# A change to a kernel

A Trainium2 kernel in Tile for eight cores. Each change is traced through the code before it is run; then its result is given, and at the end why.

## The inputs

From the reference program:

~~~python
D_MODEL = 1024
BATCH = 1
SEQ = 256
DEPTH = 2
GRID_W = 64
CTX_LEN = 256
BLOCK_Q = 128
RET_CHUNK = 128
ROPE_THETA = 10000.0
EPS = 1e-6
RET_HEADS = 8
RET_HEAD_DIM = 64
GQA_HEADS = 8
GQA_KV_HEADS = 2
GQA_HEAD_DIM = 64
GQA_GROUP = GQA_HEADS // GQA_KV_HEADS
MLA_HEADS = 8
MLA_Q_RANK = 384
MLA_KV_RANK = 256
MLA_NOPE = 64
MLA_ROPE = 32
MLA_V = 64
FFN_DIM = 2816
N_EXPERTS = 8
TOP_K = 2
EXPERT_DIM = 3584
RET_W = RET_HEADS * RET_HEAD_DIM
GQA_QW = GQA_HEADS * GQA_HEAD_DIM
GQA_KW = GQA_KV_HEADS * GQA_HEAD_DIM
L0_WIDTHS = (RET_W, RET_W, RET_W, RET_W, GQA_QW, GQA_KW, GQA_KW)
L0_IN = sum(L0_WIDTHS)
L0_SPLITS = tuple(int(v) for v in np.cumsum(L0_WIDTHS)[:-1])
L1_WIDTHS = (MLA_Q_RANK, MLA_KV_RANK, MLA_ROPE)
L1_IN = sum(L1_WIDTHS)
L1_SPLITS = tuple(int(v) for v in np.cumsum(L1_WIDTHS)[:-1])
kernel_name = "hybrid_retention_gqa_mla_moe_dit"
~~~

The reference program's inputs, by name, type and shape, before any split over the cores:

~~~text
x: bfloat16 [1, 256, 1024]
c: bfloat16 [1, 1024]
ctx: bfloat16 [1, 256, 1024]
c_ctx: bfloat16 [1024]
l0_ada_w: bfloat16 [1024, 6144]
l0_ada_b: bfloat16 [6144]
l0_norm1_g: bfloat16 [1024]
l0_norm2_g: bfloat16 [1024]
l0_w_in: bfloat16 [1024, 2816]
l0_ret_log_decay: bfloat16 [2, 8]
l0_q_norm_g: bfloat16 [64]
l0_k_norm_g: bfloat16 [64]
l0_w_out: bfloat16 [1024, 1024]
l0_ffn_w1: bfloat16 [1024, 2816]
l0_ffn_w3: bfloat16 [1024, 2816]
l0_ffn_w2: bfloat16 [2816, 1024]
l1_ada_w: bfloat16 [1024, 6144]
l1_ada_b: bfloat16 [6144]
l1_norm1_g: bfloat16 [1024]
l1_norm2_g: bfloat16 [1024]
l1_w_in: bfloat16 [1024, 672]
l1_q_lora_g: bfloat16 [384]
l1_kv_lora_g: bfloat16 [256]
l1_w_uq: bfloat16 [384, 768]
l1_w_ukv: bfloat16 [256, 1024]
l1_q_nope_g: bfloat16 [64]
l1_q_rope_g: bfloat16 [32]
l1_k_nope_g: bfloat16 [64]
l1_k_rope_g: bfloat16 [32]
l1_w_out: bfloat16 [512, 1024]
l1_router: bfloat16 [1024, 8]
l1_exp_w1: bfloat16 [8, 1024, 3584]
l1_exp_w3: bfloat16 [8, 1024, 3584]
l1_exp_w2: bfloat16 [8, 3584, 1024]
~~~

## The kernel

This version passes the check below. Parts that the changes do not touch are left out, as marked.

~~~python
import numpy as np
import concourse.bass as bass
from concourse import mybir
BF = mybir.dt.bfloat16
F32 = mybir.dt.float32
ACT = mybir.ActivationFunctionType
ALU = mybir.AluOpType
AX = mybir.AxisListType
GROUPS = [list(range(8))]
EPS = 1e-6
NE = 8
AXES = ("core_a", "core_b", "hbm")
DBG = None
def input_shard_spec():
    a = AXES
    return {
        "x": (None, a, None),
        "ctx": (None, a, None),
        "c": (None, a),
        "c_ctx": (a,),
        "l0_ada_w": (a, None),
        "l1_ada_w": (a, None),
# ... lines 23 to 29 left out
def rope_tables(rot_dim):
    n = 256
    row = np.repeat(np.arange(4), 64).astype(np.float32)
    col = np.tile(np.arange(64), 4).astype(np.float32)
    ad = rot_dim // 2
    inv = (10000.0 ** (-np.arange(0, ad, 2, dtype=np.float32) / ad)).astype(np.float32)
    ang = np.concatenate([row[:, None] * inv, col[:, None] * inv], axis=-1)
    return (np.repeat(np.cos(ang), 2, axis=1).astype(np.float32),
            np.repeat(np.sin(ang), 2, axis=1).astype(np.float32))
def kernel(tc, ins, outs):
    nc = tc.nc
    V, S, G, T, SP = nc.vector, nc.scalar, nc.gpsimd, nc.tensor, nc.sync
# ... lines 42 to 47 left out
    ENG = [mybir.EngineType.PE, mybir.EngineType.Activation, mybir.EngineType.DVE]
    pid = SP.partition_id()
    with tc.sbuf_pool(name="sb", bufs=1) as P, \
         tc.psum_pool(name="ps", bufs=1) as PS, \
         tc.manual_schedule(engines={mybir.EngineType.SP}):
        END = {"cc": 0, "xtok": 0, "vst": 0, "lgst": 0, "ada0": 1, "ada1": 1, "wqk": 1, "wtk": 1, "lg": 1, "grow": 1, "tcb": 1, "tsb": 1,
# ... lines 54 to 62 left out
        CAP = 207 * 1024
        st = [0]
        placed = []
        ESTART = [3, 3, 3, 4, 5, 6, 7.1, 7.2]
        ESLOT = [0, 1, 2, 3, 4, 5, 0, 1]
        EBYTES = 7168 + 7168 + 8192
        for e in range(NE):
            placed.append((CAP - EBYTES * (ESLOT[e] + 1), EBYTES, ESTART[e], 7 + 0.1 * e))
        def sb(shape, dt, name, end=None):
            n = 2 if dt == BF else 4
            for x in shape[1:]:
                n *= x
            n = (n + 31) // 32 * 32
            a, b = st[0], END.get(name, 8) if end is None else end
            busy = sorted((o, m) for o, m, c, d in placed if c <= b and a <= d)
            if b <= 2:
                off = CAP - n
                for o, m in sorted(busy, key=lambda t: -(t[0] + t[1])):
                    if o < off + n and off < o + m:
                        off = o - n
                off = off // 32 * 32
            else:
                off = 0
                for o, m in busy:
                    if o < off + n and off < o + m:
                        off = o + m
            if not (0 <= off and off + n <= CAP): print("FAIL", name, n, a, b, [x for x in sorted(placed) if x[2] <= b and a <= x[3]])
            assert 0 <= off and off + n <= CAP, (name, off, n)
            placed.append((off, n, a, b))
            return P.tile(shape, dt, name=name, tag=name, offset=off)
        nt_ = [0]
        def tmp(shape, dt, name):
            nt_[0] += 1
            return sb(shape, dt, f"{name}_{nt_[0]}", end=st[0])
        bcount = [0]
        brange = [0, 8]
        def bank(dt=F32, at=None, n=1):
            if at is None:
                at = brange[0] + bcount[0] % (brange[1] - brange[0])
                bcount[0] += 1
            return PS.tile([128, n * (512 if dt == F32 else 1024)], dt, name=f"bank{at}", tag=f"bank{at}_{n}", offset=2048 * at)
        def dbg(name, ap):
            if DBG is not None:
                d = nc.dram_tensor("dbg_" + name, list(ap.shape), ap.dtype)
                nc.gpsimd.dma_start(out=d[:], in_=ap)
                DBG.append("dbg_" + name)
        def after(tile_elem, src_elem, eng=None):
            (eng or G).tensor_copy(tile_elem, src_elem)
        cc = sb([128, 2], BF, "cc")
        SP.dma_start(out=cc[:, 0:1], in_=ins["c"][0].unsqueeze(1))
        S.dma_start(out=cc[:, 1:2], in_=ins["c_ctx"][:].unsqueeze(1))
        ada0 = sb([128, 6144], BF, "ada0")
        SP.dma_start(out=ada0[:, 0:2048], in_=ins["l0_ada_w"][:, 0:2048])
        xtok = sb([64, 1024], BF, "xtok")
        SP.dma_start(out=xtok[0:32, :], in_=ins["x"][0])
        SP.dma_start(out=xtok[32:64, :], in_=ins["ctx"][0])
# ... lines 119 to 123 left out
        SP.dma_start(out=vst[0:48, :], in_=ins["l0_ada_b"].rearrange("(a p) -> a p", p=128))
        SP.dma_start(out=vst[48:96, :], in_=ins["l1_ada_b"].rearrange("(a p) -> a p", p=128))
# ... lines 126 to 128 left out
        SP.dma_start(out=lgst[0:3, :], in_=ins["l1_q_lora_g"].rearrange("(a p) -> a p", p=128))
        SP.dma_start(out=lgst[3:5, :], in_=ins["l1_kv_lora_g"].rearrange("(a p) -> a p", p=128))
# ... lines 131 to 138 left out
        goff = {}
        def head_loads(dep):
            after(wqk[0:1, 0, 0:1], dep)
            win = ins["l0_w_in"].rearrange("(k p) n -> p k n", p=128)
            kvg = pid // 4
            SP.dma_start(out=wqk[:, :, 0:64], in_=win[:, :, bass.ds(pid * 64, 64)])
            SP.dma_start(out=wqk[:, :, 64:128], in_=win[:, :, bass.ds(pid * 64 + 512, 64)])
            SP.dma_start(out=wtk[:, :, 128:192], in_=win[:, :, bass.ds(pid * 64 + 2048, 64)])
            SP.dma_start(out=wtk[:, :, 192:256], in_=win[:, :, bass.ds(kvg * 64 + 2560, 64)])
            SP.dma_start(out=wtk[:, :, 256:320], in_=win[:, :, bass.ds(kvg * 64 + 2688, 64)])
            SP.dma_start(out=wtk[:, :, 0:64], in_=win[:, :, bass.ds(pid * 64 + 1024, 64)])
            SP.dma_start(out=wtk[:, :, 64:128], in_=win[:, :, bass.ds(pid * 64 + 1536, 64)])
        def late_loads():
            SP.dma_start(out=ada0[:, 2048:6144], in_=ins["l0_ada_w"][:, 2048:6144])
            o = 0
            for k, n in (("l0_q_norm_g", 64), ("l0_k_norm_g", 64), ("l1_q_nope_g", 64), ("l1_k_nope_g", 64),
                         ("l1_q_rope_g", 32), ("l1_k_rope_g", 32)):
                SP.dma_start(out=grow[:, o:o + n], in_=ins[k][:].unsqueeze(0).broadcast_to([128, n]))
                goff[k] = o
                o += n
            SP.dma_start(out=tcb[:], in_=cosb[:].rearrange("(t p) n -> p t n", p=128))
            SP.dma_start(out=tsb[:], in_=sinb[:].rearrange("(t p) n -> p t n", p=128))
        idf = sb([128, 128], F32, "idf")
        G.memset(idf[:], 1.0)
        G.affine_select(out=idf[:], in_=idf[:], pattern=[[-1, 128]], compare_op=ALU.is_equal, fill=0.0,
                        base=0, channel_multiplier=1)
# ... lines 165 to 171 left out
        G.affine_select(out=triU[:], in_=one1[:], pattern=[[1, 128]], compare_op=ALU.is_gt, fill=0.0, base=0, channel_multiplier=-1)
        triE = sb([8, 3, 8], BF, "triE")
        G.affine_select(out=triE[:, 0:2, :], in_=one1[0:8, 0:16].rearrange("p (a e) -> p a e", a=2), pattern=[[0, 2], [1, 8]],
                        compare_op=ALU.is_gt, fill=0.0, base=0, channel_multiplier=-1)
        G.affine_select(out=triE[:, 2, :], in_=one1[0:8, 0:8], pattern=[[1, 8]],
                        compare_op=ALU.is_equal, fill=0.0, base=0, channel_multiplier=-1)
# ... lines 178 to 181 left out
        I32 = mybir.dt.int32
        def rsqrt(dst, src):
            shp = list(src.shape)
            yi = tmp(shp, I32, "yi")
            V.tensor_scalar(yi[:], src.bitcast(I32), -0.5, float(0x5f375a86), op0=ALU.mult, op1=ALU.add)
            y = yi[:].bitcast(F32)
            t = tmp(shp, F32, "yt")
            for i in range(2):
                V.tensor_tensor(out=t[:], in0=y, in1=y, op=ALU.mult)
                V.scalar_tensor_tensor(t[:], t[:], -0.5, src, op0=ALU.mult, op1=ALU.mult)
                V.scalar_tensor_tensor(dst if i == 1 else y, t[:], 1.5, y, op0=ALU.add, op1=ALU.mult)
# ... lines 193 to 200 left out
        sc = sb([128, 2, 2], BF, "sc")
        V.tensor_copy(sc[:, 0, :], scf[:])
        V.tensor_tensor(out=sc[:, 1, :], in0=scf[:], in1=sc[:, 0, :], op=ALU.subtract)
# ... lines 204 to 211 left out
        def ada_part(rhs, psum, w, j0, j1):
            for j in range(j0, j1):
                T.matmul(psum[:, 4 * (j - j0):4 * (j - j0) + 4], lhsT=w[:, j * 128:(j + 1) * 128],
                         rhs=rhs[:].rearrange("p z t -> p (z t)"), start=True, stop=True)
        def allgather(dst, src, pattern):
            with tc.collective(replica_groups=GROUPS, shared_outs=[dst], sems=1) as cc_:
                (recv,) = cc_.sems
                n = cc_.remote_dma_broadcast_einops(dst, src, remote_sem=recv, repeat=pattern)
                cc_.wait_inc(recv, n, acquire=[dst])
        def alltoall(dst, src, pattern):
            with tc.collective(replica_groups=GROUPS, shared_outs=[dst], sems=1) as cc_:
                (recv,) = cc_.sems
                n = cc_.remote_dma_broadcast_einops(dst, src, remote_sem=recv, rearrange=pattern)
                cc_.wait_inc(recv, n, acquire=[dst])
        def warm_pe(n, src, at):
            wz = tmp([128, 128], BF, "wz")
            G.memset(wz[:], 0.0)
            after(wz[0:1, 0:1], src)
            pb = bank(at=at)
            for _ in range(n):
                T.matmul(pb[:], lhsT=wz[:], rhs=zer[:], start=True, stop=True)
        mod = [sb([128, 48, 2], F32, "mod0"), sb([128, 48, 2], F32, "mod1")]
        W = {}
        def weight_loads(dep):
            wo0 = sb([128, 8, 1024], BF, "wo0")
            after(wo0[0:1, 0, 0:1], dep)
            wo_v = ins["l0_w_out"]
            SP.dma_start(out=wo0[0:64, :, :], in_=wo_v[0:512, :].rearrange("(r p) n -> p r n", p=64))
            SP.dma_start(out=wo0[64:128, :, :], in_=wo_v[512:1024, :].rearrange("(r p) n -> p r n", p=64))
            fw13 = sb([128, 2, 8, 352], BF, "fw13")
            fw1, fw3 = fw13[:, 0], fw13[:, 1]
            SP.dma_start(out=fw1, in_=ins["l0_ffn_w1"].rearrange("(k p) n -> p k n", p=128))
            SP.dma_start(out=fw3, in_=ins["l0_ffn_w3"].rearrange("(k p) n -> p k n", p=128))
            fw2 = sb([128, 3, 1024], BF, "fw2")
            SP.dma_start(out=fw2[:, 0:2, :], in_=ins["l0_ffn_w2"][0:256, :].rearrange("(k p) n -> p k n", p=128))
            SP.dma_start(out=fw2[0:96, 2, :], in_=ins["l0_ffn_w2"][256:352, :])
            wi1 = sb([128, 8, 672], BF, "wi1")
            SP.dma_start(out=wi1[:], in_=ins["l1_w_in"].rearrange("(k p) n -> p k n", p=128))
            wuq = sb([128, 3, 96], BF, "wuq")
            SP.dma_start(out=wuq[:], in_=ins["l1_w_uq"].rearrange("(k p) n -> p k n", p=128)[:, :, bass.ds(pid * 96, 96)])
            wukv = sb([128, 2, 128], BF, "wukv")
            SP.dma_start(out=wukv[:], in_=ins["l1_w_ukv"].rearrange("(k p) n -> p k n", p=128)[:, :, bass.ds(pid * 128, 128)])
            SP.dma_start(out=tmm[:], in_=csm[:].rearrange("(t p) n -> p t n", p=128))
            SP.dma_start(out=tkr[0:32, :], in_=csm[bass.ds(pid * 32, 32), :])
            SP.dma_start(out=rtr[:], in_=ins["l1_router"].rearrange("(k p) e -> p k e", p=128))
            W.update(wo0=wo0, fw1=fw1, fw3=fw3, fw2=fw2, wi1=wi1, wuq=wuq, wukv=wukv)
        def ada_exchange(parts, tag, rhs, fin=True):
            ncol = sum(2 * (p[3] - p[2]) for p in parts)
            pa = sb([128, ncol], F32, "pa" + tag)
            off = 0
            for ip, (l, w, j0, j1) in enumerate(parts):
                pb = bank(at=None if fin else 5 + ip)
                n = 2 * (j1 - j0)
                ada_part(rhs if fin else rhs[ip], pb, w, j0, j1)
                V.tensor_reduce(pa[:, off:off + n].rearrange("p (j t) -> p j t", t=2),
                                pb[:, 0:2 * n].rearrange("p (j z t) -> p j t z", z=2, t=2), axis=AX.X, op=ALU.add)
                off += n
            pg = sb([128, 8, ncol], F32, "pg" + tag)
            W["pg" + tag] = pg
            if tag == "a":
                head_loads(pa[0:1, 0:1])
            allgather(pg[:], pa[:], "R p f -> S p R f")
            def finish():
                sm = sb([128, ncol], F32, "sm" + tag)
                V.tensor_reduce(sm[:], pg[:].rearrange("p r f -> p f r"), axis=AX.X, op=ALU.add)
                off = 0
                for (l, w, j0, j1) in parts:
                    n = j1 - j0
                    V.tensor_tensor(out=mod[l][:, j0:j1, :], in0=sm[:, off:off + 2 * n].rearrange("p (j t) -> p j t", t=2),
                                    in1=vt[:, 48 * l + j0:48 * l + j1].unsqueeze(2).broadcast_to([128, n, 2]), op=ALU.add)
                    off += 2 * n
            if not fin:
                return finish
            finish()
        ada_exchange([(0, ada0, 0, 16)], "a", sc)
        gsc = [[sb([128, 8, 2], F32, f"gsc{l}{i}") for i in range(2)] for l in range(2)]
        def mk_gain(l, i):
            j = 8 + 24 * i
            V.scalar_tensor_tensor(gsc[l][i][:], mod[l][:, j:j + 8, :], 1.0,
                                   vt[:, 96 + 16 * l + 8 * i:104 + 16 * l + 8 * i].unsqueeze(2).broadcast_to([128, 8, 2]),
                                   op0=ALU.add, op1=ALU.mult)
# ... lines 293 to 297 left out
        V.tensor_copy(xT[:], px[:, 0:512].rearrange("p (k t) -> p k t", t=64))
        def split(hi, lo, src):
            S.copy(hi, src)
            V.tensor_tensor(out=lo, in0=src, in1=hi, op=ALU.subtract)
        def norm_mod(dst, src, l, i, nt, tg, gain_first=True, pm=None):
            if pm is None:
                sq = tmp([128, 8, nt], BF, "sq" + tg)
# ... lines 305 to 318 left out
            else:
                v4 = lambda a: a
                bc = lambda a: a[:, :, 0:1].broadcast_to([128, 8, 32])
            rb = r[:].unsqueeze(1).broadcast_to([128, 8, nt])
            if gain_first:
                G.tensor_tensor(out=v4(xg[:]), in0=v4(src), in1=bc(g0), op=ALU.mult)
                V.tensor_tensor(out=xg[:], in0=xg[:], in1=rb, op=ALU.mult)
            else:
                V.tensor_tensor(out=xg[:], in0=src, in1=rb, op=ALU.mult)
                V.tensor_tensor(out=v4(xg[:]), in0=v4(xg[:]), in1=bc(g0), op=ALU.mult)
            V.tensor_tensor(out=v4(dst), in0=v4(xg[:]), in1=bc(s0), op=ALU.add)
        def residual(dst, psum, prev, gate, nt, sq, pm, k0, k1, kb=0):
            d, p, g = dst[:, k0:k1, :], psum[:, nt * (k0 - kb):nt * (k1 - kb)], gate[:, k0:k1]
            if nt == 64:
                V.tensor_tensor(out=d.rearrange("p k (a t) -> p k a t", a=2), in0=p.rearrange("p (k a t) -> p k a t", a=2, t=32), in1=g, op=ALU.mult)
            else:
                V.tensor_tensor(out=d, in0=p.rearrange("p (k t) -> p k t", t=nt), in1=g, op=ALU.mult)
            V.tensor_tensor(out=d, in0=d, in1=prev[:, k0:k1, :], op=ALU.add)
            S.activation(sq[:, k0:k1, :], d, ACT.Square)
            if pm is not None:
                for k in range(k0, k1):
                    T.matmul(pm[:, 0:nt], lhsT=onesd[:], rhs=sq[:, k, :], start=(k == 0), stop=(k == 7))
        hf = sb([128, 8, 64], F32, "hf")
        h1 = sb([128, 2, 8, 64], BF, "h1")
        norm_mod(hf[:], xT[:], 0, 0, 64, "a", False)
        dbg("h1", hf[:])
        split(h1[:, 0], h1[:, 1], hf[:])
        ada1 = sb([128, 6144], BF, "ada1")
        hA = sb([128, 2, 8, 2, 8, 32], BF, "hA")
        with tc.collective(replica_groups=GROUPS, shared_outs=[hA[:]], sems=4) as cc_:
            for a in range(2):
                for z in range(2):
                    n = cc_.remote_dma_broadcast_einops(hA[:, z, :, a], h1[:, z, :, 32 * a:32 * a + 32], remote_sem=cc_.sems[2 * z + a],
                                                        repeat="R p k t -> S p k R t")
            after(ada0[0:1, 2048:2049], h1[0:1, 1, 7, 63:64])
            late_loads()
            after(ada1[0:1, 0:1], h1[0:1, 1, 7, 63:64])
            SP.dma_start(out=ada1[:], in_=ins["l1_ada_w"][:])
            for a in range(2):
                for z in range(2):
                    cc_.wait_inc(cc_.sems[2 * z + a], n, acquire=[hA[:, z, :, a]])
        st[0] = 1
        sc2 = sb([128, 2, 2], BF, "sc2", end=1)
        after(sc2[0:1, 0, 0:1], hA[0:1, 1, 0, 0, 0, 0:1])
        G.tensor_copy(sc2[:], sc[:])
        ada_exchange([(0, ada0, 16, 48)], "b", sc2)
        weight_loads(W["pgb"][0:1, 0, 0:1])
        wo0, fw1, fw3, fw2, wi1, wuq, wukv = (W[k] for k in ("wo0", "fw1", "fw3", "fw2", "wi1", "wuq", "wukv"))
        mk_gain(0, 1)
        lgf = sb([128, 2], F32, "lgf")
        V.tensor_copy(lgf[:], lg[:])
        dist = sb([128, 2, 256], F32, "dist")
        after(dist[0:1, 0, 0:1], h1[0:1, 1, 7, 63:64])
        G.iota(dist[:], pattern=[[-128, 2], [1, 256]], base=0, channel_multiplier=-1,
               allow_small_or_imprecise_dtypes=True)
        dA = sb([128, 2, 256], F32, "dA")
        dB = sb([128, 2, 256], F32, "dB")
        t1 = sb([128, 2, 256], F32, "dt1")
        t2 = sb([128, 2, 256], F32, "dt2")
        lg256 = sb([128, 2], F32, "lg256")
        V.tensor_scalar(lg256[:], lgf[:], 256.0, None, op0=ALU.mult)
        lgn1 = sb([128, 1], F32, "lgn1")
        V.tensor_scalar(lgn1[:], lgf[:, 1:2], -1.0, None, op0=ALU.mult)
        V.tensor_scalar(t1[:], dist[:], 0.0, None, op0=ALU.max)
        S.activation(t1[:], t1[:], ACT.Exp, scale=lgf[:, 0:1])
        V.scalar_tensor_tensor(dA[:], dist[:], 0.0, t1[:], op0=ALU.is_ge, op1=ALU.mult)
        V.tensor_scalar(t2[:], dist[:], -1.0, 0.0, op0=ALU.mult, op1=ALU.max)
        S.activation(t2[:], t2[:], ACT.Exp, scale=lgf[:, 1:2])
        V.scalar_tensor_tensor(t2[:], dist[:], 0.0, t2[:], op0=ALU.is_le, op1=ALU.mult)
        V.tensor_tensor(out=dA[:], in0=dA[:], in1=t2[:], op=ALU.add)
        V.tensor_scalar(dA[:], dA[:], 0.125, None, op0=ALU.mult)
        S.activation(t1[:], dist[:], ACT.Exp, scale=lgf[:, 0:1], bias=lg256[:, 0:1])
        S.activation(t2[:], dist[:], ACT.Exp, scale=lgn1[:], bias=lg256[:, 1:2])
        V.tensor_tensor(out=dB[:], in0=t1[:], in1=t2[:], op=ALU.add)
        V.tensor_scalar(dB[:], dB[:], 0.125, None, op0=ALU.mult)
        tC = sb([128, 4, 2, 64], F32, "tC")
        tS = sb([128, 2, 2, 64], F32, "tS")
# ... lines 396 to 398 left out
        for z in range(2):
            gz = growf[:, 64 * z:64 * z + 64].unsqueeze(1).broadcast_to([128, 2, 64])
            V.tensor_tensor(out=tC[:, 0:2, z, :], in0=tcb[:], in1=gz, op=ALU.mult)
            V.tensor_tensor(out=tS[:, 0:2, z, :], in0=tsb[:], in1=gz, op=ALU.mult)
            V.tensor_copy(tC[:, 2:4, z, :], gz)
        def tok_lhs(hall, z, k, i):
            return hall[:, z, k].rearrange("p a r t -> p (a r t)")[:, 128 * i:128 * i + 128]
        ZK = [(z, k) for z in range(2) for k in range(8)]
        rqT = sb([64, 512], F32, "rqT")
        rkT = sb([64, 512], F32, "rkT")
        tok = sb([128, 4, 320], F32, "tok")
        qs = sb([128, 8], F32, "qs")
        qr = sb([128, 8], F32, "qr")
# ... lines 412 to 414 left out
        rp = sb([128, 4, 2, 64], F32, "rp", end=1)
        aqT = sb([64, 512], F32, "aqT")
        akT = sb([64, 512], F32, "akT")
        pq = bank(at=7)
        ev1 = lambda a, e: a.rearrange("p z (d e) -> p z d e", e=2)[:, :, :, e]
        def scale_rows(i0, i1):
            c = slice(2 * i0, 2 * i1)
            V.tensor_scalar(qs[:, c], qs[:, c], EPS, None, op0=ALU.add)
            rsqrt(qr[:, c], qs[:, c])
            V.tensor_tensor(out=aqk[:, i0:i1], in0=rp[:, i0:i1],
                            in1=qr[:, c].rearrange("p (i z) -> p i z", z=2).unsqueeze(3).broadcast_to([128, i1 - i0, 2, 64]), op=ALU.mult)
            for i in range(i0, i1):
                T.transpose(pq[:, i * 128:(i + 1) * 128], aqk[:, i].rearrange("p z d -> p (z d)"), idf[:])
            t = slice(128 * i0, 128 * i1)
            V.tensor_copy(aqT[:, t], pq[0:64, t])
            S.copy(akT[:, t], pq[64:128, t])
        for i in range(4):
            pt = bank(at=i)
            for n, (z, k) in enumerate(ZK):
                T.matmul(pt[:, 0:320], lhsT=tok_lhs(hA, z, k, i), rhs=wtk[:, k, :], start=(n == 0), stop=(n == 15))
            V.tensor_copy(tok[:, i, :], pt[:, 0:320])
            jq = tmp([128, 64], F32, "jq")
            for z in range(2):
                S.activation(jq[:], pt[:, 128 + 64 * z:192 + 64 * z], ACT.Square, scale=0.125, accum_out=qs[:, 2 * i + z:2 * i + z + 1])
            qk = tok[:, i, 128:256].rearrange("p (z d) -> p z d", z=2)
            if i < 2:
                G.tensor_tensor(out=qb[:, i], in0=qk, in1=tS[:, i], op=ALU.mult)
                G.tensor_tensor(out=qn[:, i], in0=qk, in1=tC[:, i], op=ALU.mult)
                G.tensor_tensor(out=ev1(rp[:, i], 0), in0=ev1(qn[:, i], 0), in1=ev1(qb[:, i], 1), op=ALU.subtract)
                G.tensor_tensor(out=ev1(rp[:, i], 1), in0=ev1(qn[:, i], 1), in1=ev1(qb[:, i], 0), op=ALU.add)
            else:
                G.tensor_tensor(out=rp[:, i], in0=qk, in1=tC[:, i], op=ALU.mult)
            if i == 2:
                scale_rows(0, 3)
        pqk = bank(at=4)
        for i, (z, k) in enumerate(ZK):
            T.matmul(pqk[:], lhsT=wqk[:, k, :], rhs=hA[:, z, k].rearrange("p a r t -> p (a r t)"), start=(i == 0), stop=(i == 15))
        scale_rows(3, 4)
        V.tensor_copy(rqT[:], pqk[0:64, :])
        S.copy(rkT[:], pqk[64:128, :])
        rv = tok[:, :, 0:64]
        av = tok[:, :, 256:320]
        sg = sb([128, 4, 64], F32, "sg")
        S.activation(sg[:], tok[:, :, 64:128], ACT.Tanh, scale=0.5)
        V.scalar_tensor_tensor(sg[:], sg[:], 1.0, tok[:, :, 64:128], op0=ALU.add, op1=ALU.mult)
        brange[:] = [0, 7]
        warm_pe(5, tok[0:1, 3, 0:1], 7)
        sdx = sb([128, 2, 256], F32, "sdx")
        sdc = sb([128, 2, 512], F32, "sdc")
        pA = bank()
        for m in range(2):
            T.matmul(pA[:, 256 * m:256 * m + 256], lhsT=rkT[:, 128 * m:128 * m + 128], rhs=rqT[:, 0:256], start=True, stop=True)
        V.tensor_tensor(out=sdx[:].rearrange("p m n -> p (m n)"), in0=pA[:], in1=dA[:].rearrange("p m n -> p (m n)"), op=ALU.mult)
        for m in range(2):
            pB = bank()
            T.matmul(pB[:], lhsT=rkT[:, 256 + 128 * m:384 + 128 * m], rhs=rqT[:], start=True, stop=True)
            V.tensor_tensor(out=sdc[:, m, 0:256], in0=pB[:, 0:256], in1=dB[:, m, :], op=ALU.mult)
            V.tensor_tensor(out=sdc[:, m, 256:512], in0=pB[:, 256:512], in1=dA[:, m, :], op=ALU.mult)
        warm_pe(3, sdx[0:1, 0, 0:1], 7)
        po = bank()
        for i in range(4):
            blocks = []
            if i < 2:
                blocks += [(sdx[:, m, 128 * i:128 * i + 128], rv[:, m, :]) for m in range(2)]
            blocks += [(sdc[:, m, 128 * i:128 * i + 128], rv[:, 2 + m, :]) for m in range(2)]
            for b, (l, r) in enumerate(blocks):
                T.matmul(po[:, 64 * i:64 * i + 64], lhsT=l, rhs=r, start=(b == 0), stop=(b == len(blocks) - 1))
        cat = sb([128, 4, 128], F32, "cat")
        st6 = sb([128, 4, 6], F32, "st6")
        mv = sb([128, 4, 2], F32, "mv")
        for i in range(4):
            V.bn_stats(st6[:, i, :], po[:, 64 * i:64 * i + 64])
            V.bn_aggr(mv[:, i, :], st6[:, i, :])
        warm_pe(3, mv[0:1, 0, 0:1], 7)
        gv = sb([128, 4], F32, "gv")
        V.tensor_scalar(gv[:], mv[:, :, 1], EPS, None, op0=ALU.add)
        grs = sb([128, 4], F32, "grs")
        rsqrt(grs[:], gv[:])
        V.tensor_scalar(grs[:], grs[:], 0.5, None, op0=ALU.mult)
        on = sb([128, 4, 64], F32, "on")
        for i in range(4):
            V.tensor_scalar(on[:, i, :], po[:, 64 * i:64 * i + 64], mv[:, i, 0:1], grs[:, i:i + 1], op0=ALU.subtract, op1=ALU.mult)
        V.tensor_tensor(out=cat[:, :, 0:64], in0=on[:], in1=sg[:], op=ALU.mult)
        def attend(qT, kT, vtile, nq, keys, oname, dt):
            pms, nms = [], sb([128, nq], F32, oname + "nm")
            prob = sb([128, nq, 512], dt, oname + "p")
            sums = sb([128, nq], F32, oname + "s")
            for i in range(nq):
                lo, hi = keys(i)
                pS = bank()
                T.matmul(pS[:, 0:128 * (hi - lo)], lhsT=qT(i), rhs=kT[:, 128 * lo:128 * hi], start=True, stop=True)
                V.tensor_reduce(nms[:, i:i + 1], pS[:, 0:128 * (hi - lo)], axis=AX.X, op=ALU.max, negate=True)
                S.activation(prob[:, i, 0:128 * (hi - lo)], pS[:, 0:128 * (hi - lo)], ACT.Exp, bias=nms[:, i:i + 1],
                             accum_out=sums[:, i:i + 1])
                if nq == 4:
                    warm_pe(2, sums[0:1, i:i + 1], 7)
            rs = sb([128, nq], F32, oname + "r")
            V.reciprocal(rs[:], sums[:])
            pO = bank()
            for i in range(nq):
                lo, hi = keys(i)
                n = hi - lo
                pT = bank(dt)
                for m in range(n):
                    T.transpose(pT[:, 128 * m:128 * m + 128], prob[:, i, 128 * m:128 * m + 128], ident[:] if dt == BF else idf[:])
                pTs = tmp([128, 512], dt, oname + "pt")
                if i % 2 == 0:
                    V.tensor_copy(pTs[:, 0:128 * n], pT[:, 0:128 * n])
                else:
                    S.copy(pTs[:, 0:128 * n], pT[:, 0:128 * n])
                if nq == 4:
                    warm_pe(2, pTs[0:1, 0:1], 7)
                for m in range(n):
                    T.matmul(pO[:, 64 * i:64 * i + 64], lhsT=pTs[:, 128 * m:128 * m + 128], rhs=vtile[:, lo + m, :],
                             start=(m == 0), stop=(m == n - 1))
            return pO, rs
        pO, rs = attend(lambda i: aqT[:, 128 * i:128 * i + 128], akT, av, 4, lambda i: (0, 4) if i < 2 else (2, 4), "ga", F32)
        V.tensor_tensor(out=cat[:, :, 64:128], in0=pO[:, 0:256].rearrange("p (i d) -> p i d", d=64),
                        in1=rs[:].unsqueeze(2).broadcast_to([128, 4, 64]), op=ALU.mult)
        dbg("cat", cat[:])
        pc = bank()
        for i in range(4):
            T.transpose(pc[:, 128 * i:128 * i + 128], cat[:, i, :], idf[:])
        oS = sb([128, 2, 8, 2, 32], BF, "oS")
        for a in range(2):
            split(oS[:, 0, :, a, :], oS[:, 1, :, a, :], pc[:, 256 * a:256 * a + 256].rearrange("p (s t) -> p s t", t=32))
        oR = sb([128, 2, 8, 64], BF, "oR")
        alltoall(oR[:], oS[:].rearrange("p z s a t -> p z s (a t)"), "R p z S f -> S p z R f")
        brange[:] = [0, 8]
        EW = []
        def load_expert(dep):
            e = len(EW)
            o = CAP - EBYTES * (ESLOT[e] + 1)
            w1 = P.tile([128, 8, 448], BF, name=f"ew1_{e}", tag=f"ew1_{e}", offset=o)
            w3 = P.tile([128, 8, 448], BF, name=f"ew3_{e}", tag=f"ew3_{e}", offset=o + 7168)
            w2 = P.tile([128, 4, 1024], BF, name=f"ew2_{e}", tag=f"ew2_{e}", offset=o + 14336)
            EW.append((w1, w3, w2))
            if dep is not None:
                after(w1[0:1, 0, 0:1], dep)
            SP.dma_start(out=w1[:], in_=ins["l1_exp_w1"][e].rearrange("(k p) n -> p k n", p=128))
            SP.dma_start(out=w3[:], in_=ins["l1_exp_w3"][e].rearrange("(k p) n -> p k n", p=128))
            SP.dma_start(out=w2[:, 0:3, :], in_=ins["l1_exp_w2"][e][0:384, :].rearrange("(k p) n -> p k n", p=128))
            SP.dma_start(out=w2[:, 3, :], in_=ins["l1_exp_w2"][e][320:448, :])
        st[0] = 2
        def gate_bc(l, j, nt):
            g = mod[l][:, 8 * j:8 * j + 8, :]
            if nt == 64:
                return g.unsqueeze(3).broadcast_to([128, 8, 2, 32])
            return g[:, :, 0:1].broadcast_to([128, 8, 32])
        v4 = lambda a: a.rearrange("p k (a t) -> p k a t", a=2)
        x1 = sb([128, 8, 64], F32, "x1")
        sq1 = sb([128, 8, 64], BF, "sq1", end=2)
        h2 = sb([128, 2, 8, 64], BF, "h2")
        hf2 = sb([128, 8, 64], F32, "hf2")
        s2f = sb([128, 2, 8, 2], BF, "s2f", end=2)
        S.copy(s2f[:, 0], mod[0][:, 24:32, :])
        G.tensor_tensor(out=s2f[:, 1], in0=mod[0][:, 24:32, :], in1=s2f[:, 0], op=ALU.subtract)
        ps2 = bank(at=3)
        FT = ((0, 128), (128, 128), (256, 96))
        sc3 = sb([128, 2, 2], BF, "sc3", end=2)
        after(sc3[0:1, 0, 0:1], cat[0:1, 3, 127:128])
        G.tensor_copy(sc3[:], sc[:])
        with tc.manual_schedule(engines={mybir.EngineType.SP, mybir.EngineType.PE, mybir.EngineType.DVE, mybir.EngineType.Activation}):
            fin_c = ada_exchange([(1, ada1, 0, 48)], "c", [sc3], fin=False)
            fin_c()
            mk_gain(1, 0)
            mk_gain(1, 1)
            s3 = sb([128, 2, 8, 2], BF, "s3", end=2)
            S.copy(s3[:, 0], mod[1][:, 0:8, :])
            G.tensor_tensor(out=s3[:, 1], in0=mod[1][:, 0:8, :], in1=s3[:, 0], op=ALU.subtract)
            pw = [bank(at=0), bank(at=1)]
            pm2 = bank(at=4)
            for j in range(8):
# ... lines 588 to 696 left out
        def piece_sum(p):
            pz = bank(at=p)
            for r in range(8):
                for z in range(2):
                    T.matmul(pz[:, 0:128], lhsT=ident[:], rhs=fr[p][:, r, z].rearrange("p k t -> p (k t)"),
                             start=(r == 0 and z == 0), stop=(r == 7 and z == 1))
            k = slice(2 * p, 2 * p + 2)
            gb = gsc[1][0][:, k, :].unsqueeze(3).broadcast_to([128, 2, 2, 32])
            residual(x2, pz, x1, gate_bc(0, 5, 64), 64, sq2, None, 2 * p, 2 * p + 2, 2 * p)
            V.tensor_tensor(out=v4(xg2[:, k]), in0=v4(x2[:, k]), in1=gb, op=ALU.mult)
            split(h3[:, 0, k, :], h3[:, 1, k, :], xg2[:, k])
        def piece_front(p):
            for k in (2 * p, 2 * p + 1):
                for z in range(2):
                    T.matmul(pl1[0:64, 0:384], lhsT=h3[:, z, k, :], rhs=wi1[:, k, 0:384], start=(k == 0 and z == 0), stop=(k == 7 and z == 1))
                    T.matmul(pl2[0:64, 0:288], lhsT=h3[:, z, k, :], rhs=wi1[:, k, 384:672], start=(k == 0 and z == 0), stop=(k == 7 and z == 1))
        with tc.manual_schedule(engines={mybir.EngineType.SP, mybir.EngineType.PE}):
# ... lines 714 to 728 left out
        load_expert(fr[3][0:1, 0, 0, 0, 0:1])
        after(wo1[0:1, 0, 0:1], fr[3][0:1, 0, 0, 0, 0:1])
        SP.dma_start(out=wo1[:], in_=ins["l1_w_out"].rearrange("(r p) n -> p r n", p=128))
        with tc.manual_schedule(engines={mybir.EngineType.SP, mybir.EngineType.PE, mybir.EngineType.DVE, mybir.EngineType.Activation}):
# ... lines 733 to 737 left out
            s4b = sb([128, 8, 32], F32, "s4b", end=4)
            after(s4b[0:1, 0, 0:1], r3[0:1, 0:1])
            G.tensor_copy(s4b[:], mod[1][:, 24:32, 0:1].broadcast_to([128, 8, 32]))
            psr = bank(at=3)
            for k in range(8):
                T.matmul(psr[0:32, 0:8], lhsT=s4b[:, k, :], rhs=rtf[:, k, :], start=(k == 0), stop=(k == 7))
            ps4 = [bank(at=h) for h in range(2)]
            for k in range(8):
                T.transpose(ps4[k // 4][0:32, 128 * (k % 4):128 * (k % 4) + 128], s4b[:, k, :], idf[:])
            lss = sb([64, 3], F32, "lss")
            junk = sb([64, 384], BF, "junk")
            S.activation(junk[:, 0:384], u3[:, 0:384], ACT.Square, scale=384.0 ** -0.5, accum_out=lss[:, 0:1])
            S.activation(junk[:, 0:256], u3[:, 384:640], ACT.Square, scale=256.0 ** -0.5, accum_out=lss[:, 1:2])
            S.activation(junk[:, 0:32], u3[:, 640:672], ACT.Square, scale=32.0 ** -0.5, accum_out=lss[:, 2:3])
            V.tensor_scalar(lss[:], lss[:], EPS, None, op0=ALU.add)
            lr = sb([64, 3], F32, "lr")
            rsqrt(lr[:], lss[:])
            lat = sb([64, 768], F32, "lat")
            V.memset(lat[:, 640:768], 0.0)
# ... lines 757 to 759 left out
            kS = sb([64, 32], F32, "kS")
            V.memset(tkr[32:64, 0:32], 1.0)
            V.memset(tkr[32:64, 32:64], 0.0)
            gkr = growf[0:64, goff["l1_k_rope_g"]:goff["l1_k_rope_g"] + 32]
            V.tensor_tensor(out=kC[:], in0=tkr[:, 0:32], in1=gkr, op=ALU.mult)
            V.tensor_tensor(out=kS[:], in0=tkr[:, 32:64], in1=gkr, op=ALU.mult)
            krn = sb([64, 2, 32], F32, "krn")
            V.scalar_tensor_tensor(krn[:, 0, :], u3[:, 640:672], lr[:, 2:3], kC[:], op0=ALU.mult, op1=ALU.mult)
            V.scalar_tensor_tensor(krn[:, 1, :], u3[:, 640:672], lr[:, 2:3], kS[:], op0=ALU.mult, op1=ALU.mult)
            ev = lambda a, e: a.rearrange("p (d e) -> p d e", e=2)[:, :, e]
            V.tensor_tensor(out=ev(lat[:, 704:736], 0), in0=ev(krn[:, 0, :], 0), in1=ev(krn[:, 1, :], 1), op=ALU.subtract)
            V.tensor_tensor(out=ev(lat[:, 704:736], 1), in0=ev(krn[:, 0, :], 1), in1=ev(krn[:, 1, :], 0), op=ALU.add)
            pt6 = bank()
            for k in range(6):
                T.transpose(pt6[:, 64 * k:64 * k + 64], lat[:, 128 * k:128 * k + 128], idf[0:64, 0:64])
            latf = sb([128, 6, 64], F32, "latf")
            lq = sb([128, 2, 3, 32], BF, "lq", end=5)
            lkv = sb([128, 2, 2, 64], BF, "lkv", end=5)
            lkr = sb([96, 2, 64], BF, "lkr", end=5)
            gl = lambda k0, k1, n: lgn[:, k0:k1].unsqueeze(2).broadcast_to([128, k1 - k0, n])
            p3v = lambda k0, k1: pt6[:, 64 * k0:64 * k1].rearrange("p (k t) -> p k t", t=64)
            V.tensor_tensor(out=latf[:, 3:5, :], in0=p3v(3, 5), in1=gl(3, 5, 64), op=ALU.mult)
            split(lkv[:, 0], lkv[:, 1], latf[:, 3:5, :])
            V.tensor_tensor(out=latf[:, 0:3, 0:32], in0=p3v(0, 3)[:, :, 0:32], in1=gl(0, 3, 32), op=ALU.mult)
            split(lq[:, 0], lq[:, 1], latf[:, 0:3, 0:32])
            split(lkr[64:96, 0], lkr[64:96, 1], pt6[64:96, 320:384])
            sRb = sb([32, 8], F32, "sRb", end=6)
            V.tensor_copy(sRb[:], psr[0:32, 0:8])
            s4r = sb([32, 1024], F32, "s4r", end=6)
            for h in range(2):
                S.copy(s4r[:, 512 * h:512 * h + 512], ps4[h][0:32, :])
        lA = sb([128, 2, 2, 2, 8, 32], BF, "lA")
        lQ = sb([128, 2, 3, 8, 32], BF, "lQ", end=5)
        lK = sb([96, 2, 2, 8, 32], BF, "lK", end=5)
        with tc.collective(replica_groups=GROUPS, shared_outs=[lA[:], lQ[:], lK[:]], sems=4) as cc_:
            for z in range(2):
                n = cc_.remote_dma_broadcast_einops(lA[:, z], lkv[:, z].rearrange("p k (a t) -> p k a t", a=2), remote_sem=cc_.sems[z],
# ... lines 797 to 807 left out
        load_expert(lA[0:1, 0, 0, 0, 0, 0:1])
        fl = lambda a: a.rearrange("p a r t -> p (a r t)")
        pkv = bank()
        for i in range(4):
            for z in range(2):
                for k in range(2):
                    T.matmul(pkv[:, 128 * i:128 * i + 128], lhsT=fl(lA[:, z, k])[:, 128 * i:128 * i + 128], rhs=wukv[:, k, :],
                             start=(k == 0 and z == 0), stop=(k == 1 and z == 1))
        pq1 = bank()
# ... lines 817 to 821 left out
        nq = sb([128, 6, 64], F32, "nq")
# ... lines 823 to 830 left out
        V.tensor_tensor(out=nsq[:], in0=nq[:], in1=nq[:], op=ALU.mult)
        rsq = sb([128, 2, 32], F32, "rsq")
        V.tensor_tensor(out=rsq[:], in0=qro[:], in1=qro[:], op=ALU.mult)
# ... lines 834 to 852 left out
        V.tensor_tensor(out=nq[:], in0=nq[:], in1=nr[:, 0:6].unsqueeze(2).broadcast_to([128, 6, 64]), op=ALU.mult)
        qcat = sb([128, 2, 96], F32, "qcat")
        kn = sb([128, 4, 64], F32, "kn")
        V.tensor_tensor(out=qcat[:, :, 0:64], in0=nq[:, 0:2, :], in1=gN[:, 0:2, :], op=ALU.mult)
        V.tensor_tensor(out=kn[:], in0=nq[:, 2:6, :], in1=gN[:, 2:6, :], op=ALU.mult)
        V.tensor_tensor(out=qro[:], in0=qro[:], in1=nr[:, 6:8].unsqueeze(2).broadcast_to([128, 2, 32]), op=ALU.mult)
        qrs = sb([128, 2, 32], F32, "qrs")
        V.tensor_tensor(out=qrs[:], in0=qro[:], in1=qS[:], op=ALU.mult)
        V.tensor_tensor(out=qro[:], in0=qro[:], in1=qC[:], op=ALU.mult)
        e2 = lambda a, e: a.rearrange("p i (d e) -> p i d e", e=2)[:, :, :, e]
        V.tensor_tensor(out=e2(qcat[:, :, 64:96], 0), in0=e2(qro[:], 0), in1=e2(qrs[:], 1), op=ALU.subtract)
        V.tensor_tensor(out=e2(qcat[:, :, 64:96], 1), in0=e2(qro[:], 1), in1=e2(qrs[:], 0), op=ALU.add)
# ... lines 865 to 874 left out
        G.tensor_tensor(out=mkT[64:96, :], in0=fl(lK[64:96, 0]), in1=fl(lK[64:96, 1]), op=ALU.add)
        pO1, rs1 = attend(lambda i: mqT[:, 128 * i:128 * i + 128], mkT, mv1, 2, lambda i: (0, 4), "ma", BF)
        mo = sb([128, 2, 2, 64], BF, "mo")
        V.tensor_tensor(out=mo[:], in0=pO1[:, 0:128].rearrange("p (i d) -> p i d", d=64).unsqueeze(2).broadcast_to([128, 2, 2, 64]),
                        in1=rs1[:].unsqueeze(2).unsqueeze(3).broadcast_to([128, 2, 2, 64]), op=ALU.mult)
# ... lines 880 to 892 left out
        with tc.manual_schedule(engines={mybir.EngineType.SP, mybir.EngineType.PE, mybir.EngineType.DVE, mybir.EngineType.Activation}):
# ... lines 894 to 935 left out
            ga = sb([32, 2, 8], F32, "ga")
# ... lines 937 to 964 left out
        for b_ in pu:
            T.matmul(b_[:], lhsT=zer[:, 0:128], rhs=zer[:], start=True, stop=True)
        for b_ in pgy:
# ... lines 968 to 993 left out
        V.tensor_tensor(out=s1[:], in0=s1[:], in1=s2[:], op=ALU.subtract)
# ... lines 995 to 1027 left out
        SGT = sb([128, 4, 256], BF, "SGT")
        def gate_matrix():
# ... lines 1030 to 1037 left out
            SG = sb([128, 2, 512], BF, "SG", end=7.3)
# ... lines 1039 to 1048 left out
        py = pgy
# ... lines 1050 to 1054 left out
        def sreg(e):
            return T.shape_register(e)
        def up(e):
            w1, w3, w2 = EW[e]
            for f in range(4):
                c = (0, 128, 256, 320)[f]
                lo = 64 if f == 3 else 0
                for z, w in ((0, w1), (1, w3)):
                    for k in range(8):
                        T.matmul(pu[f][:, 256 * z:256 * z + 256].shape_from_register(sreg(e)), lhsT=w[:, k, c:c + 128],
                                 rhs=xg[e][:, k // 4, k % 4, :].shape_from_register(sreg(e)), start=(k == 0), stop=(k == 7))
                S.activation(th[f][lo:128, :], pu[f][lo:128, 0:256], ACT.Silu)
                V.tensor_tensor(out=ea[e % 2][lo:128, f, :], in0=th[f][lo:128, :], in1=pu[f][lo:128, 256:512], op=ALU.mult)
        def down(e):
            w1, w3, w2 = EW[e]
            for k in range(8):
                c = 256 * (k % 4)
                for f in range(4):
                    T.matmul(py[k // 4][:, c:c + 256].shape_from_register(sreg(e)), lhsT=w2[:, f, 128 * k:128 * k + 128],
                             rhs=ea[e % 2][:, f, :].shape_from_register(sreg(e)), start=(f == 0), stop=(f == 3))
            S.copy(ys[0][:, :, bass.ds(offs[e], 256)], py[0][:].rearrange("p (k s) -> p k s", k=4))
            V.tensor_copy(ys[1][:, :, bass.ds(offs[e], 256)], py[1][:].rearrange("p (k s) -> p k s", k=4))
            st[0] = 7 + 0.1 * (e + 1)
            if len(EW) < NE:
                load_expert(None)
# ... lines 1080 to 1119 left out
        V.tensor_tensor(out=xo[:], in0=pyz[:, 0:256].rearrange("p (k t) -> p k t", t=32), in1=gate_bc(1, 5, 32), op=ALU.mult)
        xob = sb([128, 8, 32], BF, "xob")
        V.tensor_tensor(out=xob[:], in0=xo[:], in1=x3[:], op=ALU.add)
# ... lines 1123 to 1129 left out
        SP.dma_start(out=out.rearrange("(r t) d -> t r d", t=32), in_=xall[:])
~~~

## The check

Each version is built for the chip and then run in the instruction-level simulator with its race detector on. The run must end, and the outputs must be finite and agree with the reference within bounds. A version can fail by a data race, a semaphore race, a deadlock, NaN or inf, wrong values, a read of memory that it has not written, or a refusal by the build. The simulator fills memory that was never written with NaN and refuses most reads of bytes that still belong to an earlier tile. Tile gives a tile its slot at its first write; tiles of one tag take their slots in the order in which the code first writes them, while other ready work may be reordered; a deadlock over slots is found when the kernel is built.

## Change 1, to the kernel above

~~~diff
--- before.py
+++ after.py
@@ -359,12 +359,10 @@
                     cc_.wait_inc(cc_.sems[2 * z + a], n, acquire=[hA[:, z, :, a]])
         st[0] = 1
         sc2 = sb([128, 2, 2], BF, "sc2", end=1)
-        after(sc2[0:1, 0, 0:1], hA[0:1, 1, 0, 0, 0, 0:1])
-        G.tensor_copy(sc2[:], sc[:])
-        ada_exchange([(0, ada0, 16, 48)], "b", sc2)
-        weight_loads(W["pgb"][0:1, 0, 0:1])
-        wo0, fw1, fw3, fw2, wi1, wuq, wukv = (W[k] for k in ("wo0", "fw1", "fw3", "fw2", "wi1", "wuq", "wukv"))
-        mk_gain(0, 1)
+        def late_ada(dep):
+            after(sc2[0:1, 0, 0:1], dep, V)
+            V.tensor_copy(sc2[:], sc[:])
+            return ada_exchange([(0, ada0, 16, 48)], "b", [sc2], fin=False)
         lgf = sb([128, 2], F32, "lgf")
         V.tensor_copy(lgf[:], lg[:])
         dist = sb([128, 2, 256], F32, "dist")
@@ -445,6 +443,9 @@
             else:
                 G.tensor_tensor(out=rp[:, i], in0=qk, in1=tC[:, i], op=ALU.mult)
             if i == 2:
+                fin_b = late_ada(tok[0:1, 1, 0:1])
+                weight_loads(W["pgb"][0:1, 0, 0:1])
+                wo0, fw1, fw3, fw2, wi1, wuq, wukv = (W[k] for k in ("wo0", "fw1", "fw3", "fw2", "wi1", "wuq", "wukv"))
                 scale_rows(0, 3)
         pqk = bank(at=4)
         for i, (z, k) in enumerate(ZK):
@@ -457,44 +458,6 @@
         sg = sb([128, 4, 64], F32, "sg")
         S.activation(sg[:], tok[:, :, 64:128], ACT.Tanh, scale=0.5)
         V.scalar_tensor_tensor(sg[:], sg[:], 1.0, tok[:, :, 64:128], op0=ALU.add, op1=ALU.mult)
-        brange[:] = [0, 7]
-        warm_pe(5, tok[0:1, 3, 0:1], 7)
-        sdx = sb([128, 2, 256], F32, "sdx")
-        sdc = sb([128, 2, 512], F32, "sdc")
-        pA = bank()
-        for m in range(2):
-            T.matmul(pA[:, 256 * m:256 * m + 256], lhsT=rkT[:, 128 * m:128 * m + 128], rhs=rqT[:, 0:256], start=True, stop=True)
-        V.tensor_tensor(out=sdx[:].rearrange("p m n -> p (m n)"), in0=pA[:], in1=dA[:].rearrange("p m n -> p (m n)"), op=ALU.mult)
-        for m in range(2):
-            pB = bank()
-            T.matmul(pB[:], lhsT=rkT[:, 256 + 128 * m:384 + 128 * m], rhs=rqT[:], start=True, stop=True)
-            V.tensor_tensor(out=sdc[:, m, 0:256], in0=pB[:, 0:256], in1=dB[:, m, :], op=ALU.mult)
-            V.tensor_tensor(out=sdc[:, m, 256:512], in0=pB[:, 256:512], in1=dA[:, m, :], op=ALU.mult)
-        warm_pe(3, sdx[0:1, 0, 0:1], 7)
-        po = bank()
-        for i in range(4):
-            blocks = []
-            if i < 2:
-                blocks += [(sdx[:, m, 128 * i:128 * i + 128], rv[:, m, :]) for m in range(2)]
-            blocks += [(sdc[:, m, 128 * i:128 * i + 128], rv[:, 2 + m, :]) for m in range(2)]
-            for b, (l, r) in enumerate(blocks):
-                T.matmul(po[:, 64 * i:64 * i + 64], lhsT=l, rhs=r, start=(b == 0), stop=(b == len(blocks) - 1))
-        cat = sb([128, 4, 128], F32, "cat")
-        st6 = sb([128, 4, 6], F32, "st6")
-        mv = sb([128, 4, 2], F32, "mv")
-        for i in range(4):
-            V.bn_stats(st6[:, i, :], po[:, 64 * i:64 * i + 64])
-            V.bn_aggr(mv[:, i, :], st6[:, i, :])
-        warm_pe(3, mv[0:1, 0, 0:1], 7)
-        gv = sb([128, 4], F32, "gv")
-        V.tensor_scalar(gv[:], mv[:, :, 1], EPS, None, op0=ALU.add)
-        grs = sb([128, 4], F32, "grs")
-        rsqrt(grs[:], gv[:])
-        V.tensor_scalar(grs[:], grs[:], 0.5, None, op0=ALU.mult)
-        on = sb([128, 4, 64], F32, "on")
-        for i in range(4):
-            V.tensor_scalar(on[:, i, :], po[:, 64 * i:64 * i + 64], mv[:, i, 0:1], grs[:, i:i + 1], op0=ALU.subtract, op1=ALU.mult)
-        V.tensor_tensor(out=cat[:, :, 0:64], in0=on[:], in1=sg[:], op=ALU.mult)
         def attend(qT, kT, vtile, nq, keys, oname, dt):
             pms, nms = [], sb([128, nq], F32, oname + "nm")
             prob = sb([128, nq, 512], dt, oname + "p")
@@ -506,8 +469,6 @@
                 V.tensor_reduce(nms[:, i:i + 1], pS[:, 0:128 * (hi - lo)], axis=AX.X, op=ALU.max, negate=True)
                 S.activation(prob[:, i, 0:128 * (hi - lo)], pS[:, 0:128 * (hi - lo)], ACT.Exp, bias=nms[:, i:i + 1],
                              accum_out=sums[:, i:i + 1])
-                if nq == 4:
-                    warm_pe(2, sums[0:1, i:i + 1], 7)
             rs = sb([128, nq], F32, oname + "r")
             V.reciprocal(rs[:], sums[:])
             pO = bank()
@@ -522,25 +483,90 @@
                     V.tensor_copy(pTs[:, 0:128 * n], pT[:, 0:128 * n])
                 else:
                     S.copy(pTs[:, 0:128 * n], pT[:, 0:128 * n])
-                if nq == 4:
-                    warm_pe(2, pTs[0:1, 0:1], 7)
                 for m in range(n):
                     T.matmul(pO[:, 64 * i:64 * i + 64], lhsT=pTs[:, 128 * m:128 * m + 128], rhs=vtile[:, lo + m, :],
                              start=(m == 0), stop=(m == n - 1))
             return pO, rs
-        pO, rs = attend(lambda i: aqT[:, 128 * i:128 * i + 128], akT, av, 4, lambda i: (0, 4) if i < 2 else (2, 4), "ga", F32)
-        V.tensor_tensor(out=cat[:, :, 64:128], in0=pO[:, 0:256].rearrange("p (i d) -> p i d", d=64),
-                        in1=rs[:].unsqueeze(2).broadcast_to([128, 4, 64]), op=ALU.mult)
-        dbg("cat", cat[:])
-        pc = bank()
-        for i in range(4):
-            T.transpose(pc[:, 128 * i:128 * i + 128], cat[:, i, :], idf[:])
+        sdx = sb([128, 2, 256], F32, "sdx")
+        sdc = sb([128, 2, 512], F32, "sdc")
+        cat = sb([128, 4, 128], F32, "cat")
+        nms = sb([128, 4], F32, "ganm")
+        prob = sb([128, 4, 512], F32, "gap")
+        sums = sb([128, 4], F32, "gas")
+        rs = sb([128, 4], F32, "gar")
+        pTs = [sb([128, 512], F32, f"gapt{i}", end=1) for i in range(4)]
         oS = sb([128, 2, 8, 2, 32], BF, "oS")
-        for a in range(2):
-            split(oS[:, 0, :, a, :], oS[:, 1, :, a, :], pc[:, 256 * a:256 * a + 256].rearrange("p (s t) -> p s t", t=32))
+        lohi = lambda i: (0, 4) if i < 2 else (2, 4)
+        def gscore(i, at):
+            lo, hi = lohi(i)
+            w = 128 * (hi - lo)
+            pS = bank(at=at)
+            T.matmul(pS[:, 0:w], lhsT=aqT[:, 128 * i:128 * i + 128], rhs=akT[:, 128 * lo:128 * hi], start=True, stop=True)
+            V.tensor_reduce(nms[:, i:i + 1], pS[:, 0:w], axis=AX.X, op=ALU.max, negate=True)
+            S.activation(prob[:, i, 0:w], pS[:, 0:w], ACT.Exp, bias=nms[:, i:i + 1], accum_out=sums[:, i:i + 1])
+        def rscore_c(m, at):
+            pB = bank(at=at)
+            T.matmul(pB[:], lhsT=rkT[:, 256 + 128 * m:384 + 128 * m], rhs=rqT[:], start=True, stop=True)
+            V.tensor_tensor(out=sdc[:, m, 0:256], in0=pB[:, 0:256], in1=dB[:, m, :], op=ALU.mult)
+            V.tensor_tensor(out=sdc[:, m, 256:512], in0=pB[:, 256:512], in1=dA[:, m, :], op=ALU.mult)
+        with tc.manual_schedule(engines={mybir.EngineType.SP, mybir.EngineType.PE, mybir.EngineType.DVE, mybir.EngineType.Activation}):
+            gscore(0, 1)
+            pA = bank(at=0)
+            for m in range(2):
+                T.matmul(pA[:, 256 * m:256 * m + 256], lhsT=rkT[:, 128 * m:128 * m + 128], rhs=rqT[:, 0:256], start=True, stop=True)
+            V.tensor_tensor(out=sdx[:].rearrange("p m n -> p (m n)"), in0=pA[:], in1=dA[:].rearrange("p m n -> p (m n)"), op=ALU.mult)
+            rscore_c(0, 2)
+            gscore(1, 3)
+            rscore_c(1, 4)
+            gscore(2, 5)
+            gscore(3, 6)
+            po = bank(at=0)
+            for i in range(4):
+                blocks = []
+                if i < 2:
+                    blocks += [(sdx[:, m, 128 * i:128 * i + 128], rv[:, m, :]) for m in range(2)]
+                blocks += [(sdc[:, m, 128 * i:128 * i + 128], rv[:, 2 + m, :]) for m in range(2)]
+                for b_, (l, r) in enumerate(blocks):
+                    T.matmul(po[:, 64 * i:64 * i + 64], lhsT=l, rhs=r, start=(b_ == 0), stop=(b_ == len(blocks) - 1))
+            for i in range(4):
+                lo, hi = lohi(i)
+                pT = bank(at=(1, 3, 5, 6)[i])
+                for m in range(hi - lo):
+                    T.transpose(pT[:, 128 * m:128 * m + 128], prob[:, i, 128 * m:128 * m + 128], idf[:])
+                S.copy(pTs[i][:, 0:128 * (hi - lo)], pT[:, 0:128 * (hi - lo)])
+            V.reciprocal(rs[:], sums[:])
+            st6 = sb([128, 4, 6], F32, "st6")
+            mv = sb([128, 4, 2], F32, "mv")
+            for i in range(4):
+                V.bn_stats(st6[:, i, :], po[:, 64 * i:64 * i + 64])
+            for i in range(4):
+                V.bn_aggr(mv[:, i, :], st6[:, i, :])
+            gv = sb([128, 4], F32, "gv")
+            V.tensor_scalar(gv[:], mv[:, :, 1], EPS, None, op0=ALU.add)
+            grs = sb([128, 4], F32, "grs")
+            rsqrt(grs[:], gv[:])
+            V.tensor_scalar(grs[:], grs[:], 0.5, None, op0=ALU.mult)
+            on = sb([128, 4, 64], F32, "on")
+            for i in range(4):
+                V.tensor_scalar(on[:, i, :], po[:, 64 * i:64 * i + 64], mv[:, i, 0:1], grs[:, i:i + 1], op0=ALU.subtract, op1=ALU.mult)
+            V.tensor_tensor(out=cat[:, :, 0:64], in0=on[:], in1=sg[:], op=ALU.mult)
+            pO = bank(at=2)
+            for i in range(4):
+                lo, hi = lohi(i)
+                for m in range(hi - lo):
+                    T.matmul(pO[:, 64 * i:64 * i + 64], lhsT=pTs[i][:, 128 * m:128 * m + 128], rhs=av[:, lo + m, :],
+                             start=(m == 0), stop=(m == hi - lo - 1))
+            pc = bank(at=4)
+            V.tensor_tensor(out=cat[:, :, 64:128], in0=pO[:, 0:256].rearrange("p (i d) -> p i d", d=64),
+                            in1=rs[:].unsqueeze(2).broadcast_to([128, 4, 64]), op=ALU.mult)
+            for i in range(4):
+                T.transpose(pc[:, 128 * i:128 * i + 128], cat[:, i, :], idf[:])
+            for a in range(2):
+                split(oS[:, 0, :, a, :], oS[:, 1, :, a, :], pc[:, 256 * a:256 * a + 256].rearrange("p (s t) -> p s t", t=32))
+            fin_b()
+            mk_gain(0, 1)
         oR = sb([128, 2, 8, 64], BF, "oR")
         alltoall(oR[:], oS[:].rearrange("p z s a t -> p z s (a t)"), "R p z S f -> S p z R f")
-        brange[:] = [0, 8]
         EW = []
         def load_expert(dep):
             e = len(EW)
@@ -769,7 +795,7 @@
             ev = lambda a, e: a.rearrange("p (d e) -> p d e", e=2)[:, :, e]
             V.tensor_tensor(out=ev(lat[:, 704:736], 0), in0=ev(krn[:, 0, :], 0), in1=ev(krn[:, 1, :], 1), op=ALU.subtract)
             V.tensor_tensor(out=ev(lat[:, 704:736], 1), in0=ev(krn[:, 0, :], 1), in1=ev(krn[:, 1, :], 0), op=ALU.add)
-            pt6 = bank()
+            pt6 = bank(at=2)
             for k in range(6):
                 T.transpose(pt6[:, 64 * k:64 * k + 64], lat[:, 128 * k:128 * k + 128], idf[0:64, 0:64])
             latf = sb([128, 6, 64], F32, "latf")
~~~

### Trace

1. The hunks, in order.
 - Hunk 1: the "b" modulation exchange, `weight_loads`, the unpacking of `W` and `mk_gain(0, 1)` leave the start of phase 1. `late_ada` now fills `sc2` on VectorE and passes `fin=False`.
 - Hunk 2: at `i == 2` it calls `late_ada`, `weight_loads` and the unpacking, before `scale_rows(0, 3)`.
 - Hunks 3 to 5: the retention block, the `brange` changes and the `warm_pe` calls around it go. `attend` loses its `nq == 4` parts.
 - Hunk 6: `gscore` and `rscore_c` run in a block manual on SP, PE, DVE and Activation, with banks 0 to 6 fixed. `fin_b()` and `mk_gain(0, 1)` end it.
 - Hunk 7: `pt6` moves to bank 2.

2. `sc2`: does the exchange read it unwritten? `after(sc2[0:1, 0, 0:1], dep, V)` writes one bf16 element from `tok[0:1, 1, 0:1]`, an fp32 element, [1,1] on both sides. `V.tensor_copy(sc2[:], sc[:])` then writes all [128,2,2]. `tok[:, 1]` was written in trip 1 and the call stands in trip 2. With `fin=False`, `ada_part(rhs if fin else rhs[ip], ...)` takes `rhs[0]`, which is `sc2`, since a list of one was passed. The types agree and the bytes exist.

3. The exchange's bank is `5 + ip` = 5. `ada_part` covers j = 16 to 47, writing columns 0:4 first, 64:68 in the middle and 124:128 last. The reduce reads `pb[:, 0:128]`, so every column is written. `ncol` is 64, and `pa[:, 0:64]` matches. Live at that time are the `pt` banks 0 to 3 and `pq` in 7; `pqk` later takes 4. Bank 5 is shared with none of them. Its later user is `gscore(2, 5)`, whose write follows the reduce of `pb` through the tag.

4. Is `ada0[:, 2048:6144]` still held? Its END is 1 and `st[0]` is 1 throughout, so no phase-1 tile takes its bytes. `late_loads` filled it inside the earlier collective. Covered.

5. Can the moved exchange stall its own input? It needs `tok[:, 1]`, `sc`, `ada0` and the peers' same exchange. No part of `tok` or `hA` depends on `pgb`. `weight_loads` hangs `wo0` on `pgb` through a GpSimd copy, and SP's following DMAs wait for that. Phase 1 needs no SP work after these; `alltoall` takes its data from `oS`. Nothing on the path to the "b" send needs a weight from `weight_loads`. If GpSimd also waits for the gather before trip 3's multiply into `rp`, the peers still send, since their sends need only trips 0 to 2. No cycle is visible. The collectives keep their order on every core: `hA`, "b", `alltoall`.

6. Who reads the late modulation too early? `mod[0][:, 16:48]` and `gsc[0][1]` were written before the loop; now they are written by `fin_b()` and `mk_gain(0, 1)` at the block's end. `norm_mod` for layer 0, index 0 uses gain columns 8:16 from the "a" exchange, and `head_loads` uses none. The first printed reader of the new columns is `S.copy(s2f[:, 0], mod[0][:, 24:32, :])`, after the block. The local `wo0` and its companions are assigned in the loop before any printed use. The names resolve and the values precede their readers.

7. PE order in the manual block, by bank.
 - `gscore(0, 1)`, `pA` in 0, `rscore_c(0, 2)`, `gscore(1, 3)`, `rscore_c(1, 4)`, `gscore(2, 5)`, `gscore(3, 6)`.
 - `po` reuses 0, whose last reader is the multiply into `sdx`, earlier on DVE.
 - `pT` reuses 1, 3, 5, 6. Their readers are the row maximum on DVE and the Exp on Activation, all issued earlier.
 - `pO` reuses 2 and `pc` reuses 4, after the `sdc` multiplies.
 Is any release placed behind the instruction that awaits it? DVE's reductions and multiplies precede `reciprocal`; Activation's four Exps precede its four copies. Each release comes from an earlier listed instruction, so no circular wait appears.

8. Widths: i = 0 has `w` = 512 and keys 0:512; i = 2 and i = 3 have 256 and keys 256:512. For i = 3 the transposes read `prob[:, 3, 0:256]`, exactly what the Exp wrote, and `pTs[3][:, 0:256]` is read for m = 0, 1 against `av[:, 2]` and `av[:, 3]`. `aqT` and `akT` are complete after `scale_rows(3, 4)`. The unwritten half of `prob` is never read.

9. Accumulation in `po` and `pO`: several groups share a bank, each with its own start. The Trainium skill's PSUM page says a starting matmul clears the bits of the whole bank and leaves the data. Group i finishes before group i+1 starts, so no open sum loses its bits. The same holds for `pA`, whose two matmuls are single-step groups. Values stand.

10. Same-bank use by two engines: `split` reads `pc` with Activation and then DVE, and the a = 1 copy may come near the a = 0 subtract. These accesses are to one tile, and Tile orders same-bank accesses by two engines within a tensor. `gscore`'s Exp waits for its maximum through `nms`. No unordered pair is found.

11. DVE tail: `bn_stats` for four slices, then `bn_aggr`, `gv`, `rsqrt`, `on`, then `cat[:, :, 0:64]`. `sg` was written before the block. `cat[:, :, 64:128]` needs `pO` and `rs`, and the PE transposes of `cat` come after both halves. `fin_b` waits for `pgb` only after the `oS` work, so it delays no send of "b".

12. Removed `warm_pe`: its output was read by nobody, and each call wrote its own `wz`. No wait on real data goes with it. `brange` was restored to [0, 8] before, and now does not leave it in phase 1.

13. `pt6`: the removed `bank()` calls shift the rotation. `psr` holds 3 and `ps4` holds 0 and 1 until `sRb` and `s4r` are copied after `pt6`'s readers. A rotating number there could make PE wait for a later copy; bank 2 avoids those three. Bank 2's printed earlier user is `piece_sum(2)`, already consumed. The rotating banks `pkv` and `pq1` lie outside the printed blocks manual on PE.

14. Space: `ganm`, `gap`, `gas`, `gar` keep names and sizes; four `gapt` tiles of 2048 bytes replace four equal temporaries; phase 1's 256-byte `wz` tiles vanish. The weights are now placed after the loop's tiles, so first fit may leave different gaps. The full END table and several allocations are left out, so the total cannot be formed; demand does not grow.

15. Weighing: no fault was reached. The riskiest new access is `pt6` with the manual bank reuse, closed by `bank(at=2)` and the listed order in step 7. The remaining doubt is placement by `sb` and rotating banks in unseen lines. The forecast is a pass.

Verdict before the run: it passes the check (chance of passing: 79 in 100).

### Result

The version passed the check.

## Why change 1 passed

A near version deadlocked:

~~~text
concourse.bass_interp.DeadlockException: Deadlock detected!
Tile bank1_1573 (needed by I-1574, InstMatmult from kernel.py::775) is waiting for a slot of tag 'bank1_1' of pool 'ps' (bufs=1); all of that tag's slots are held by bank1_1533.
If the tiles on a line above must be live at the same time, raise bufs= for their tag or give some of them another tag.
If tiles on the same bytes must be live at the same time, give one of them other bytes, for example with offset= or a larger ring window.
Core 0, ins I-1575, InstMatmult from kernel.py::775 deadlocked waiting for instruction I-1574, InstMatmult from kernel.py::775 to start in instruction I-1575
[cut]
~~~

From that version to this one (the hunks that bear on the fault; 3 others are left out):

~~~diff
--- before.py
+++ after.py
@@ -771,5 +796,5 @@
             V.tensor_tensor(out=ev(lat[:, 704:736], 0), in0=ev(krn[:, 0, :], 0), in1=ev(krn[:, 1, :], 1), op=ALU.subtract)
             V.tensor_tensor(out=ev(lat[:, 704:736], 1), in0=ev(krn[:, 0, :], 1), in1=ev(krn[:, 1, :], 0), op=ALU.add)
-            pt6 = bank()
+            pt6 = bank(at=2)
             for k in range(6):
                 T.transpose(pt6[:, 64 * k:64 * k + 64], lat[:, 128 * k:128 * k + 128], idf[0:64, 0:64])
~~~

The riskiest place is `pt6`, inside the block manual on PE, DVE and Activation. There `psr` holds bank 3 and `ps4` banks 0 and 1. Their readers, `V.tensor_copy(sRb[:], psr[0:32, 0:8])` and the two `S.copy(s4r...)`, are listed after `split(lq[:, 0], ...)`, which needs `pt6`'s transposes.

The near version had `pt6 = bank()`. Its message names kernel.py::775; by the hunk header that is the `T.transpose(pt6...)` line. It waited for tag `bank1_1`, held by bank1_1533, by the code `ps4[1]`. PE awaited a slot that only a later Activation copy frees, and that copy stood behind work awaiting `pt6`: a cycle.

The rotation would explain the number, though the near version's other lines are not printed. With `fin=False` the "b" exchange takes bank 5 instead of a rotating bank, one `bank()` fewer than the old kernel, whose `pt6` would then have fallen on bank 2. If the near version still had them, the passing version drops 14 more rotating calls (pA, two pB, po, four pS, pO, four pT, pc). Unpinned, `pt6` would fall on (1 − 14) mod 8 = 3, `psr`'s bank, and likely deadlock too (not run).

`pt6 = bank(at=2)` ends the dependence on the count. The rule, from the code and the message: with bufs=1, a fixed-order block must not ask for a bank whose release it lists behind work that needs that bank.

On a chip. No chip run of this version is shown, and a pass in the simulator leaves that open.

The trace in hindsight. The forecast was right. Step 13 decided it: it names banks 0, 1 and 3, their late copies and the pin, but does not count the rotation.

Step 1 is false in "Hunk 7: `pt6` moves": the diff has six hunks, `pt6` is in the sixth and `gscore` in the fifth, as is the removal of `brange[:] = [0, 8]`. Step 3 is false in "Live at that time are the `pt` banks 0 to 3": at `i == 2` only banks 0 to 2 had been taken; bank 3 comes in the next trip. Step 6 is false in "The first printed reader of the new columns": `mk_gain(0, 1)` reads `mod[0][:, 32:40, :]` before that, inside the block and after `fin_b()`. Step 14 is inexact in "after the loop's tiles": the weights are placed in trip 2, before the `jq` of trip 3 and the temporaries of `scale_rows`. None of these alters the verdict.

Steps 6, 13 and 14 lean on left-out lines (`norm_mod`, other bank users, END). The pass settles the doubt of step 15 about placement and rotating banks, in the simulator only.

To carry over. When a change removes or pins `bank()` calls, recount the rotation for each later unpinned bank in a manual-order block, and check that its holder's last reader is not listed behind work that needs the new bank.
